# A change to a kernel

A Trainium2 kernel in Tile. Each change is traced through the code before it is run; then its result is given, and at the end why.

## The inputs

From the reference program:

~~~python
D_MODEL = 2048
BATCH = 1
SEQ = 512
DEPTH = 2
EPS = 1e-6
GRID_W = 64
HEAD_DIM = 128
ATTN_HEADS = D_MODEL // 256
KV_HEADS = max(1, ATTN_HEADS // 4)
ATTN_WIDTH = ATTN_HEADS * HEAD_DIM
KV_WIDTH = KV_HEADS * HEAD_DIM
Q_BLOCK = 128
ROPE_THETA = 10000.0
ROPE_HALF = HEAD_DIM // 2
LRU_WIDTH = D_MODEL // 2
LRU_BLOCKS = 8
LRU_BLOCK = LRU_WIDTH // LRU_BLOCKS
LRU_C = 8.0
CONV_W = 4
CONV_PAD = (2, 1)
EVEN_IN = ATTN_WIDTH + 2 * KV_WIDTH + ATTN_WIDTH + 2 * LRU_WIDTH
EVEN_MIX = ATTN_WIDTH + LRU_WIDTH
MLSTM_HEADS = 8
MLSTM_V_DIM = D_MODEL // MLSTM_HEADS
MLSTM_QK_DIM = MLSTM_V_DIM // 2
MLSTM_WIDTH = MLSTM_HEADS * MLSTM_V_DIM
MLSTM_QK_WIDTH = MLSTM_HEADS * MLSTM_QK_DIM
MLSTM_CHUNK = 128
N_GATE_SETS = 4
ODD_IN = 2 * MLSTM_QK_WIDTH + 3 * MLSTM_WIDTH + N_GATE_SETS * MLSTM_HEADS
N_EVEN = (DEPTH + 1) // 2
N_ODD = DEPTH // 2
kernel_name = 'hybrid_gqa_rglru_mlstm_encoder'
~~~

The reference program's inputs, by name, type and shape:

~~~text
x: float32 [1, 512, 2048]
norm_gain: float32 [2, 2048]
final_gain: float32 [2048]
even_w_in: float32 [1, 2048, 4608]
even_w_out: float32 [1, 2048, 2048]
q_norm_gain: float32 [1, 128]
k_norm_gain: float32 [1, 128]
conv_w: float32 [1, 4, 1024]
conv_b: float32 [1, 1024]
lru_wa: float32 [1, 2, 8, 128, 128]
lru_ba: float32 [1, 2, 1024]
lru_wx: float32 [1, 2, 8, 128, 128]
lru_bx: float32 [1, 2, 1024]
lru_lambda: float32 [1, 2, 1024]
odd_w_in: float32 [1, 2048, 8224]
odd_gate_bias: float32 [1, 4, 8]
odd_norm_gain: float32 [1, 2048]
odd_w_out: float32 [1, 2048, 2048]
~~~

## The kernel

This version passes the check below. Parts that the changes do not touch are left out, as marked.

~~~python
from collections import deque
from contextlib import ExitStack
import numpy as np
import concourse.bacc as bacc
import concourse.bass as bass
import concourse.tile as tile
from concourse import mybir
from concourse.bass_utils import run_bass_kernel_spmd
F32 = mybir.dt.float32
F32R = mybir.dt.float32r
I32 = mybir.dt.int32
AF = mybir.ActivationFunctionType
ALU = mybir.AluOpType
AX = mybir.AxisListType
P = 128
S = 512
D = 2048
NT = S // P
KT = D // P
NCH = KT // 2
EPS = 1e-6
# ... lines 22 to 31 stand in the diff
        mem = bass.MemoryType
        ent = ctx.enter_context
# ... lines 34 to 39 stand in the diff
        self.dp = ent(tc.tile_pool(name="dram", bufs=1, space=mem.DRAM))
        self.lanes = [deque(), deque()]
        self.uid = 0
    def name(self, s):
        self.uid += 1
        return f"{s}{self.uid}"
    def slot(self, s, dt=F32):
# ... lines 47 to 54 stand in the diff
        return self.cp.tile(shape, dt, tag=s, name=s)
    def add(self, lane, gen):
        self.lanes[lane].append(gen)
    def pump(self, lane, n=1):
        q = self.lanes[lane]
        while n > 0 and q:
            try:
                next(q[0])
                n -= 1
            except StopIteration:
                q.popleft()
    def drain_until(self, lane, cond):
        while not cond():
            assert self.lanes[lane], "nothing left to wait for"
            self.pump(lane)
# ... lines 70 to 81 left out
    def mean_rsqrt(self, dst, ssq, width, n):
        ms = self.small(n, f"ms{n}", 2)
        self.nc.vector.tensor_scalar(out=ms, in0=ssq, scalar1=1.0 / width, scalar2=EPS,
                                     op0=ALU.mult, op1=ALU.add)
        self.rsqrt(dst, ms, n)
        return ms
# ... lines 88 to 92 left out
        nc.scalar.activation(e, ab, AF.Exp, scale=-1.0)
# ... lines 94 to 103 left out
    def split(self, h, l, x):
        self.nc.scalar.copy(h, x)
        self.nc.vector.tensor_sub(l, x, h.bitcast(F32))
    def mm(self, out, a, b, start, stop):
# ... lines 108 to 113 stand in the diff
        self.mm(out, al, bh, start=False, stop=stop)
# ... lines 115 to 124 stand in the diff
        self.r2 = self.const([P, NT], "r2")
        self.r2s = self.const([P, NT], "r2s")
        self.ms2 = self.const([P, NT], "ms2")
        self.lamc = self.const([P, 16], "lamc")
        self.lamn = self.const([P, 16], "lamn")
        self.masks = self.const([P, 2, P], "masks")
# ... lines 131 to 136 left out
    def emit_load(self, i):
        if i >= len(self.steps):
            return
        g, c = self.steps[i]
        if g.get("ld"):
            g["ld"](c)
        raw = self.wp.tile([P, 2, 512], F32, tag="raw", name=self.name("raw"))
        self.nc.sync.dma_start(out=raw, in_=self.w_chunk(g, c))
        self.raw[i] = raw
# ... lines 146 to 151 left out
        raw = self.raw.pop(i)
# ... lines 153 to 155 left out
            wh = self.wp.tile([P, 2, 512], F32R, tag="wh", name=self.name("wh"))
            wl = self.wp.tile([P, 2, 512], F32R, tag="wl", name=self.name("wl"))
        self.split(wh, wl, raw)
        self.wsp[i] = (wh, wl)
    def bulk_mm(self, g, ps, xs, ws, b, c):
        (xh, xl), (wh, wl) = xs, ws
        f = slice(b * P, (b + 1) * P)
        for j in range(2):
            st = c == 0 and j == 0
            sp = c == NCH - 1 and j == 1
            if g["lay"] == "T":
                self.mm3(ps, wh[:, j, f], wl[:, j, f], xh[:, j, :], xl[:, j, :], st, sp)
            else:
                self.mm3(ps, xh[:, j, f], xl[:, j, f], wh[:, j, :], wl[:, j, :], st, sp)
    def run_steps(self, groups):
        self.steps = [(g, c) for g in groups for c in range(NCH)]
        self.raw, self.wsp = {}, {}
        for i in range(3):
            self.emit_load(i)
        for i in range(2):
            self.emit_split(i)
        i = 0
# ... lines 178 to 184 stand in the diff
                if not (g.get("next_res") and False):
                    self.emit_load(i + 3)
# ... lines 187 to 190 left out
                        g["ps"][b] = self.bank.tile([P, 512], F32, tag="bulk", name=self.name("bk"))
# ... lines 192 to 194 left out
                if c == NCH - 1:
                    for b in range(4):
                        g["evac"](b, g["ps"][b])
                    if g.get("after"):
                        g["after"]()
# ... lines 200 to 258 stand in the diff
        lam = self.pb[:, PB_LAM:PB_LAM + 16]
# ... lines 260 to 267 left out
        cs = self.slot2("ropecs")
# ... lines 269 to 271 left out
        gB = self.slot("ropeg")[:, 0:512].rearrange("p (g d) -> p g d", g=4)
# ... lines 273 to 281 left out
    def rope(self, out, x, which, tt, nh):
        nc = self.nc
# ... lines 284 to 290 stand in the diff
        for s in range(2):
# ... lines 292 to 294 left out
        nc.vector.tensor_mul(out.rearrange("p (h d) -> p h d", h=nh), x4,
                             tab[:, 0, tsl].unsqueeze(1).to_broadcast([P, nh, P]))
# ... lines 297 to 303 stand in the diff
        nc = self.nc
# ... lines 305 to 313 left out
    def k_gen(self):
        nc = self.nc
        ssq = self.small(8, "kssq", 1)
        for tt in range(NT):
# ... lines 318 to 321 left out
        self.kTh = self.slot2("kTh", F32R)
        self.kTl = self.slot2("kTl", F32R)
        kr = self.slot("kr")[:, 0:1024].rearrange("p (t f) -> p t f", t=NT)
        for tt in range(NT):
            self.rope(kr[:, tt, :], self.kraw[:, tt, :], 1, tt, 2)
            for h in range(2):
                nc.vector.tensor_scalar(out=kr[:, tt, h * P:(h + 1) * P], in0=kr[:, tt, h * P:(h + 1) * P],
# ... lines 329 to 339 stand in the diff
            if tt == 0:
                self.qraw[g] = [None] * NT
            if tt % 2 == 0:
                s = self.slot2("qraw")
                self.qraw[g][tt], self.qraw[g][tt + 1] = s[:, 0, :], s[:, 1, :]
            self.nc.scalar.activation(self.qraw[g][tt], ps, AF.Copy, scale=self.rcol[:, tt:tt + 1])
        return f
    def q_gen(self, g):
        nc = self.nc
        ssq = self.small(16, "qssq", 2)
        self.qT[g] = [None] * NT
        qr = [None] * NT
# ... lines 352 to 366 stand in the diff
                nc.vector.tensor_scalar(out=rq, in0=rq, scalar1=SCALE, scalar2=None, op0=ALU.mult)
            yield
    def attn_gen(self, g):
# ... lines 370 to 372 left out
        pn, pt = {}, {}
        for i in range(n + 4):
            j = i - 2
            if 0 <= j < n:
                hp, qt, e = units[j]
                if e == 0:
                    pt[hp, qt] = (self.slot("pth", F32R)[:, 0:1024].rearrange("p (j q) -> p j q", j=NT),
# ... lines 380 to 390 stand in the diff
                ph, pl = pt.pop((hp, qt))
                ps = self.psum("PV")
# ... lines 393 to 402 left out
            if i < n:
# ... lines 404 to 407 left out
                hs = slice(h * P, (h + 1) * P)
                self.mm3(ps, qT[:, 0, hs], qT[:, 1, hs], self.kTh[:, g, :], self.kTl[:, g, :])
                st = self.small(4, "att", 4)
                rq = self.rq[g][:, 4 * qt + h:4 * qt + h + 1]
# ... lines 412 to 422 stand in the diff
            nc = self.nc
# ... lines 424 to 429 left out
            if b % 2:
                self.gate_done.add(i)
                self.try_mix(i)
        return f
    def value_ready(self, i):
        self.value_done.add(i)
        self.try_mix(i)
    def try_mix(self, i):
        if i in self.gate_done and i in self.value_done:
            self.nc.vector.tensor_mul(self.mixv[i], self.mixv[i], self.gate.pop(i))
            self.mixed.add(i)
    def xlru_evac(self, g):
        def f(b, ps):
            nc = self.nc
            i = 2 * g + b // 2
            if b % 2 == 0:
                self.xpad[i] = self.slot("xpad").rearrange("p (j s) -> p j s", j=2)
                nc.gpsimd.memset(self.xpad[i][:, :, 0:2], 0.0)
                nc.gpsimd.memset(self.xpad[i][:, :, 514:516], 0.0)
            nc.vector.tensor_mul(self.xpad[i][:, b % 2, 2:514], ps, self.rB)
        return f
    def lru_gen(self, i):
        nc, pb, v = self.nc, self.pb, self.nc.vector
        xp = self.xpad[i]
        xc = self.slot2("xc")
        hl, wh, wl = [None] * 2, [None] * 2, [None] * 2
# ... lines 456 to 462 stand in the diff
                                 scale=pb[:, PB_CW + 4 * b:PB_CW + 4 * b + 1])
# ... lines 464 to 467 left out
            hl[j] = self.slot2("xchl", F32R)
            self.split(hl[j][:, 0, :], hl[j][:, 1, :], xc[:, j, :])
            ws = self.slot2("lws", F32R)
            self.split(ws[:, 0, :], ws[:, 1, :], w)
            wh[j], wl[j] = ws[:, 0, :], ws[:, 1, :]
            rr[j], ii[j] = self.slot2("lr"), self.slot2("li")
        def gates(j, d):
            b = 2 * i + j
            for gi, (dst, off) in enumerate(((rr, PB_BA), (ii, PB_BX))):
                ps = self.psum("lg")
                ws = slice((2 * gi + d) * P, (2 * gi + d + 1) * P)
                self.mm3(ps, wh[j][:, ws], wl[j][:, ws], hl[j][:, 0, :], hl[j][:, 1, :])
# ... lines 480 to 489 left out
        for d in range(2):
            nc.gpsimd.tensor_tensor(out=ii[0][:, d, :], in0=ii[0][:, d, :], in1=xc[:, 0, :], op=ALU.mult)
        yield
        gates(1, 1)
        tau = [self.slot2("ltau") for j in range(2)]
        e2 = [self.slot2("le2") for j in range(2)]
        for j in range(2):
            for d in range(2):
                c = 2 * (2 * i + j) + d
                nc.scalar.activation(tau[j][:, d, :], rr[j][:, d, :], AF.Tanh, scale=self.lamc[:, c:c + 1])
        for d in range(2):
            nc.gpsimd.tensor_tensor(out=ii[1][:, d, :], in0=ii[1][:, d, :], in1=xc[:, 1, :], op=ALU.mult)
        yield
        for j in range(2):
            for d in range(2):
                c = 2 * (2 * i + j) + d
                nc.scalar.activation(rr[j][:, d, :], rr[j][:, d, :], AF.Exp, scale=self.lamn[:, c:c + 1])
            nc.gpsimd.tensor_tensor(out=e2[j], in0=rr[j], in1=rr[j], op=ALU.mult)
        yield
        yield
        for j in range(2):
            v.scalar_tensor_tensor(out=tau[j], in0=e2[j], scalar=1.0, in1=tau[j], op0=ALU.add, op1=ALU.mult)
        for j in range(2):
            nc.scalar.activation(tau[j], tau[j], AF.Sqrt)
            nc.gpsimd.tensor_tensor(out=ii[j], in0=ii[j], in1=tau[j], op=ALU.mult)
        yield
        yield
# ... lines 517 to 526 left out
    def mix_split(self, c):
        for ln in (0, 1):
            if c not in self.mixed:
                self.drain_until(ln, lambda: c in self.mixed or not self.lanes[ln])
# ... lines 531 to 613 stand in the diff
                                   in1=self.gbias, op0=ALU.mult, op1=ALU.add)
        f = self.small(64, "gf", 1)
        f4 = f.rearrange("p (t f) -> p t f", t=NT)
# ... lines 617 to 623 stand in the diff
            v.tensor_copy(il[:, 0, :, 32 * d:32 * d + 8], g[:, :, 8 * d:8 * d + 8])
# ... lines 625 to 650 left out
        nc.scalar.activation(em, em, AF.Exp, scale=-1.0)
# ... lines 652 to 656 left out
        cols = []
        for w in range(2):
            pt = self.psum("gC")
            for tt in range(NT):
# ... lines 661 to 673 stand in the diff
            t = self.slot2("qk", F32R)
            self.split(t[:, 0, :], t[:, 1, :], ps)
            self.qk[p, b] = t
# ... lines 677 to 690 left out
    def o_evac(self, p):
        def f(tt, ps):
            nc = self.nc
# ... lines 694 to 701 stand in the diff
                hs = slice(h * 256, (h + 1) * 256)
                nc.scalar.activation(s[:, hs], hb[:, hs], AF.Square,
                                     accum_out=self.ssqh[p][:, 2 * tt + h:2 * tt + h + 1])
# ... lines 705 to 708 left out
    def z_evac(self, p):
# ... lines 710 to 716 stand in the diff
                nc.vector.scalar_tensor_tensor(out=hb[:, hs], in0=hb[:, hs],
                                               scalar=self.rh[p][:, 2 * tt + h:2 * tt + h + 1],
                                               in1=s[:, hs], op0=ALU.mult, op1=ALU.mult)
# ... lines 720 to 722 left out
        hb = self.hfb.pop(p)
# ... lines 724 to 737 left out
    def need_h(self, p):
        if p not in self.h_done:
            self.drain_until(0, lambda: p in self.h_done)
# ... lines 741 to 744 left out
        nm, dg = self.slot2("nm"), self.slot2("dg")
# ... lines 746 to 809 left out
    def h_split(self, c):
        for ln in (0, 1):
            if c not in self.hT_stored:
                self.drain_until(ln, lambda: c in self.hT_stored or not self.lanes[ln])
        raw = self.slot2("hTr")
        self.nc.sync.dma_start(out=raw, in_=self.hTd[2 * c * P:(2 * c + 2) * P, :]
# ... lines 816 to 889 stand in the diff
                add(0, self.q_gen(g))
                add(0, self.attn_gen(g))
            return f
        def after_lru(g):
            def f():
                add(1, self.lru_gen(2 * g))
                add(1, self.lru_gen(2 * g + 1))
            return f
        L = [grp(w1, 2560 + 512 * g, "T", x1, self.xlru_evac(g), after=after_lru(g)) for g in range(2)]
        Q = [grp(w1, 512 * g, "tok", x1, self.q_evac(g), after=after_q(g)) for g in range(2)]
# ... lines 900 to 918 stand in the diff
                add(0, self.head_gen(p, 0))
                add(0, self.head_gen(p, 1))
# ... lines 921 to 923 left out
        O = [grp(w2, 4096 + 512 * p, "tok", x2, self.o_evac(p)) for p in range(4)]
        Z = [grp(w2, 6144 + 512 * p, "tok", x2, self.z_evac(p), after=lambda p=p: add(1, self.hT_gen(p)))
# ... lines 926 to 933 stand in the diff
            lo = g["wqk"]
            w = self.a["odd_w_in"][2 * c * P:(2 * c + 2) * P, :]
            return [w[:, l:l + 256].rearrange("(j p) f -> p j f", p=P) for l in lo]
        return super().w_chunk(g, c)
# ... lines 938 to 955 stand in the diff
            b.build()
# ... lines 957 to 959 left out
    half = 64
# ... lines 961 to 968 left out
def kernel(**inputs):
    i = {k: np.asarray(v) for k, v in inputs.items()}
    x = i["x"][0]
    def cols(v):
        return v.reshape(-1, P).T
    def cols2(v):
        return v.reshape(2, 8, P).transpose(2, 1, 0).reshape(P, 16)
# ... lines 976 to 982 stand in the diff
    rc, rs = _rope_tables()
# ... lines 984 to 990 stand in the diff
        "masks": masks,
        "gate_bias": np.ascontiguousarray(i["odd_gate_bias"][0].reshape(32)),
        "rope_c": rc,
# ... lines 994 to 1000 stand in the diff
        "odd_w_out": np.ascontiguousarray(i["odd_w_out"][0]),
# ... lines 1002 to 1005 stand in the diff
~~~

## The check

Each version is built for the chip and then run in the instruction-level simulator with its race detector on. The run must end, and the outputs must be finite and agree with the reference within bounds. A version can fail by a data race, a semaphore race, a deadlock, NaN or inf, wrong values, a read of memory that it has not written, or a refusal by the build. The simulator fills memory that was never written with NaN and refuses most reads of bytes that still belong to an earlier tile. Tile gives a tile its slot at its first write; tiles of one tag take their slots in the order in which the code first writes them, while other ready work may be reordered; a deadlock over slots is found when the kernel is built.

## Change 1, to the kernel above

~~~diff
--- before.py
+++ after.py
@@ -22,10 +22,11 @@
 SCALE = 128 ** -0.5
 NEG = -1e30
 SLOT = 1032
-NSLOT = 40
+NSLOT = 36
 PB_BA, PB_BX, PB_LAM, PB_CW, PB_CB = 0, 16, 32, 48, 80
 PB_G1, PB_G2, PB_GN = 88, 104, 120
-PB_COLS = 136
+PB_GF = 136
+PB_COLS = 152
 class Builder:
     def __init__(self, ctx, tc, a):
         self.tc, self.nc, self.a = tc, tc.nc, a
@@ -34,6 +35,7 @@
         self.cp = ent(tc.tile_pool(name="const", bufs=1))
         self.wp = ent(tc.tile_pool(name="wts", bufs=3))
         self.sp = ent(tc.tile_pool(name="slots", bufs=NSLOT))
+        self.hp = ent(tc.tile_pool(name="halves", bufs=8))
         self.mp = ent(tc.tile_pool(name="small", bufs=4))
         self.bank = ent(tc.tile_pool(name="bulk", bufs=4, space=mem.PSUM))
         self.aux = ent(tc.tile_pool(name="aux", bufs=4, space=mem.PSUM))
@@ -47,8 +49,10 @@
         return self.sp.tile([P, SLOT], dt, tag="slot", name=self.name(s))
     def slot2(self, s, dt=F32):
         return self.slot(s, dt)[:, 0:1024].rearrange("p (a b) -> p a b", a=2)
-    def psum(self, s):
-        return self.aux.tile([P, 512], F32, tag="aux", name=self.name(s))
+    def half(self, s, dt=F32):
+        return self.hp.tile([P, 512], dt, tag="half", name=self.name(s))
+    def psum(self, s, dt=F32):
+        return self.aux.tile([P, 512], dt, tag="aux", name=self.name(s))
     def small(self, n, s, bufs=4):
         return self.mp.tile([P, n], F32, tag=f"sm_{s}", name=self.name(s), bufs=bufs)
     def const(self, shape, s, dt=F32):
@@ -108,6 +112,14 @@
         self.nc.tensor.matmul(out, a, b, start=start, stop=stop)
     def tr(self, out, x, ident):
         self.nc.tensor.transpose(out, x, ident)
+    def tr_split(self, oh, ol, xh, xl, view=None):
+        for src, dst, eng in ((xh, oh, self.nc.scalar.copy), (xl, ol, self.nc.vector.tensor_copy)):
+            ps = self.psum("tr", F32R)
+            for i in range(4):
+                c = slice(i * P, (i + 1) * P)
+                self.tr(ps[:, c], src[:, c], self.identr)
+            ps = ps.bitcast(F32)
+            eng(dst, ps if view is None else view(ps))
     def mm3(self, out, ah, al, bh, bl, start=True, stop=True):
         self.mm(out, ah, bh, start=start, stop=False)
         self.mm(out, ah, bl, start=False, stop=False)
@@ -115,10 +127,12 @@
     def load_consts(self):
         nc, a = self.nc, self.a
         self.ident = self.const([P, P], "ident")
+        self.identr = self.const([P, P], "identr", F32R)
         self.pb = self.const([P, PB_COLS], "pb")
         nc.scalar.dma_start(out=self.pb, in_=a["params"])
         nc.scalar.dma_start(out=self.ident, in_=a["ident"])
-        self.ones = self.const([P, 2], "ones")
+        nc.vector.tensor_copy(self.identr, self.ident)
+        self.ones = self.const([P, P], "ones")
         nc.gpsimd.memset(self.ones, 1.0)
         self.rcol = self.const([P, NT], "rcol")
         self.rB = self.const([P, S], "rB")
@@ -178,7 +192,7 @@
         for g in groups:
             g["ps"] = [None] * 4
             if g.get("resident"):
-                self.run_resident(g, i)
+                self.run_last(g, i)
                 i += NCH
                 continue
             for c in range(NCH):
@@ -200,59 +214,57 @@
                     self.pump(0)
                 self.pump(1)
                 i += 1
-    def run_resident(self, g, i0):
-        for c in range(2, NCH):
-            self.emit_load(i0 + c + 1)
-            self.emit_split(i0 + c)
-        for b in range(4):
-            ps = self.bank.tile([P, 512], F32, tag="bulk", name=self.name("bk"))
-            for c in range(NCH):
-                self.bulk_mm(g, ps, g["x"](c), self.wsp[i0 + c], b, c)
-                if c % 3 == 2:
-                    self.pump(0)
-            g["evac"](b, ps)
 class Layer1(Builder):
-    def start_x(self):
-        nc, a = self.nc, self.a
-        self.x1h, self.x1l = [], []
-        self.xraw = {}
-    def x1_load(self, c):
-        t = self.slot2("xr")
-        self.nc.sync.dma_start(
-            out=t, in_=self.a["xT"][2 * c * P:(2 * c + 2) * P, :].rearrange("(j p) s -> p j s", p=P))
-        self.xraw[c] = t
-    def x1_split(self, c):
+    def x_load(self, src):
+        def f(c):
+            t = self.slot2("xr")
+            self.nc.sync.dma_start(
+                out=t, in_=src[2 * c * P:(2 * c + 2) * P, :].rearrange("(j p) s -> p j s", p=P))
+            self.xraw[c] = t
+        return f
+    def x_split(self, c, lst, goff):
         nc = self.nc
         raw = self.xraw.pop(c)
-        h, l = self.slot2("x1h", F32R), self.slot2("x1l", F32R)
+        h, l = self.slot2("xh", F32R), self.slot2("xl", F32R)
         for j in range(2):
             k = 2 * c + j
-            gcol = self.pb[:, PB_G1 + k:PB_G1 + k + 1]
+            gcol = self.pb[:, goff + k:goff + k + 1]
             nc.scalar.activation(h[:, j, :], raw[:, j, :], AF.Copy, scale=gcol)
             nc.vector.scalar_tensor_tensor(out=l[:, j, :], in0=raw[:, j, :], scalar=gcol,
                                            in1=h[:, j, :].bitcast(F32), op0=ALU.mult, op1=ALU.subtract)
-        self.x1h.append(h)
-        self.x1l.append(l)
+        lst.append((h, l))
         for j in range(2):
-            nc.scalar.activation(raw[:, j, :], raw[:, j, :], AF.Square)
-            if c == 0 and j == 0:
-                self.acc1 = self.slot("acc1")[:, 0:S]
-                nc.gpsimd.tensor_copy(self.acc1, raw[:, 0, :])
-            else:
-                nc.gpsimd.tensor_tensor(out=self.acc1, in0=self.acc1, in1=raw[:, j, :], op=ALU.add)
+            self.square_acc(raw[:, j, :], raw[:, j, :], c == 0 and j == 0)
+    def square_acc(self, sq, x, first):
+        self.nc.scalar.activation(sq, x, AF.Square)
+        if first:
+            self.acc = self.half("acc")
+            self.nc.gpsimd.tensor_copy(self.acc, sq)
+        else:
+            self.nc.gpsimd.tensor_tensor(out=self.acc, in0=self.acc, in1=sq, op=ALU.add)
+    def row_rsqrt(self, dst, tiles):
+        n = len(tiles)
+        pc = self.psum("stc")
+        for i, tt in enumerate(tiles):
+            self.mm(pc[:, 2 * i:2 * i + 2], self.acc[:, tt * P:(tt + 1) * P], self.ones[:, 0:2],
+                    start=True, stop=True)
+        s = self.small(n, "rowss", 2)
+        self.nc.vector.tensor_copy(s, pc[:, 0:2 * n:2])
+        return self.mean_rsqrt(dst, s, D, n)
     def stats_gen(self):
         nc = self.nc
-        pc = self.psum("stc")
-        for tt in range(NT):
-            self.mm(pc[:, 2 * tt:2 * tt + 2], self.acc1[:, tt * P:(tt + 1) * P], self.ones, start=True, stop=True)
-        s = self.small(NT, "ssqs", 1)
-        nc.vector.tensor_copy(s, pc[:, 0:2 * NT:2])
-        self.mean_rsqrt(self.rcol, s, D, NT)
+        self.row_rsqrt(self.rcol, range(NT))
         scr = self.dp.tile([NT, P], F32, tag="rscr", name="rscr")
         nc.sync.dma_start(out=scr.rearrange("t p -> p t"), in_=self.rcol)
         nc.sync.dma_start(out=self.rB.rearrange("p (t q) -> p t q", t=NT), in_=scr.partition_broadcast(P))
         yield
         self.rope_tables()
+        yield
+    def stats2_gen(self):
+        v = self.nc.vector
+        ms = self.row_rsqrt(self.r2, range(NT))
+        v.tensor_mul(self.ms2, ms, self.r2)
+        v.tensor_scalar(out=self.r2s, in0=self.r2, scalar1=SCALE, scalar2=None, op0=ALU.mult)
         yield
     def lam_prep(self):
         nc = self.nc
@@ -284,7 +296,7 @@
         tab = self.rtab[which]
         tsl = slice(tt * P, (tt + 1) * P)
         x4 = x.rearrange("p (h d) -> p h d", h=nh)
-        tmp = self.slot("ropet")[:, 0:nh * P]
+        tmp = self.half("ropet")[:, 0:nh * P]
         xs = x.rearrange("p (h c s i) -> p h c s i", h=nh, c=2, s=2)
         ts = tmp.rearrange("p (h c s i) -> p h c s i", h=nh, c=2, s=2)
         ss = tab[:, 1, tsl].rearrange("p (c s i) -> p c s i", c=2, s=2)
@@ -297,7 +309,7 @@
         nc.vector.tensor_add(out, out, tmp)
     def tile_sumsq(self, dst, x, nh):
         nc = self.nc
-        sq = self.slot("sqt")[:, 0:nh * P]
+        sq = self.half("sqt")[:, 0:nh * P]
         nc.scalar.activation(sq, x, AF.Square)
         nc.vector.tensor_reduce(out=dst, in_=sq.rearrange("p (h d) -> p h d", h=nh), op=ALU.add, axis=AX.X)
     def kv_evac(self, tt, ps):
@@ -329,11 +341,15 @@
                                         scalar1=rk[:, 2 * tt + h:2 * tt + h + 1], scalar2=None, op0=ALU.mult)
             if tt % 2:
                 yield
-        for h in range(2):
-            ps = self.psum("kT")
-            for tt in range(NT):
-                self.tr(ps[:, tt * P:(tt + 1) * P], kr[:, tt, h * P:(h + 1) * P], self.ident)
-            self.split(self.kTh[:, h, :], self.kTl[:, h, :], ps)
+        ks = [self.slot("krs", F32R)[:, 0:1024].rearrange("p (t f) -> p t f", t=NT) for _ in range(2)]
+        self.split(ks[0], ks[1], kr)
+        for tp in range(2):
+            ts = slice(2 * tp * P, (2 * tp + 2) * P)
+            self.tr_split(self.kTh[:, :, ts].rearrange("p h (t q) -> p t h q", t=2),
+                          self.kTl[:, :, ts].rearrange("p h (t q) -> p t h q", t=2),
+                          ks[0][:, 2 * tp:2 * tp + 2, :].rearrange("p t f -> p (t f)"),
+                          ks[1][:, 2 * tp:2 * tp + 2, :].rearrange("p t f -> p (t f)"),
+                          lambda ps: ps.rearrange("p (t h q) -> p t h q", t=2, h=2))
         yield
     def q_evac(self, g):
         def f(tt, ps):
@@ -352,15 +368,14 @@
         for tt in range(NT + 1):
             if tt > 0:
                 u = tt - 1
-                ps = self.psum("qT")
-                for h in range(4):
-                    self.tr(ps[:, h * P:(h + 1) * P], qr[u][:, h * P:(h + 1) * P], self.ident)
                 self.qT[g][u] = self.slot2("qT", F32R)
-                self.split(self.qT[g][u][:, 0, :], self.qT[g][u][:, 1, :], ps)
+                self.tr_split(self.qT[g][u][:, 0, :], self.qT[g][u][:, 1, :], qr[u][0], qr[u][1])
             if tt < NT:
                 self.tile_sumsq(ssq[:, 4 * tt:4 * tt + 4], self.qraw[g][tt], 4)
-                qr[tt] = self.slot("qr")[:, 0:512]
-                self.rope(qr[tt], self.qraw[g][tt], 0, tt, 4)
+                qf = self.half("qf")
+                self.rope(qf, self.qraw[g][tt], 0, tt, 4)
+                qr[tt] = self.half("qrh", F32R), self.half("qrl", F32R)
+                self.split(qr[tt][0], qr[tt][1], qf)
             if tt == NT - 1:
                 rq = self.rq[g]
                 self.mean_rsqrt(rq, ssq, P, 16)
@@ -380,11 +395,9 @@
                                   self.slot("ptl", F32R)[:, 0:1024].rearrange("p (j q) -> p j q", j=NT))
                 ph, pl = pt[hp, qt]
                 pm = pn.pop(j)
-                ps = self.psum("PT")
-                for kt in range(NT):
-                    self.tr(ps[:, kt * P:(kt + 1) * P], pm[:, kt * P:(kt + 1) * P], self.ident)
-                v = ps.rearrange("p (j q) -> p j q", j=NT)
-                self.split(ph[:, :, e * P:(e + 1) * P], pl[:, :, e * P:(e + 1) * P], v)
+                es = slice(e * P, (e + 1) * P)
+                self.tr_split(ph[:, :, es], pl[:, :, es], pm[0], pm[1],
+                              lambda ps: ps.rearrange("p (j q) -> p j q", j=NT))
             j = i - 3
             if 0 <= j < n and units[j][2] == 1:
                 hp, qt, e = units[j]
@@ -412,11 +425,14 @@
                 nc.vector.reduce_max(out=st[:, 0:1], in_=ps, axis=AX.X)
                 nc.vector.tensor_scalar(out=st[:, 1:2], in0=st[:, 0:1], scalar1=rq, scalar2=-1.0,
                                         op0=ALU.mult, op1=ALU.mult)
-                pm = self.slot("pm")[:, 0:512]
+                pm = self.half("pm")
                 nc.scalar.activation(pm, ps, AF.Exp, bias=st[:, 1:2], scale=rq, accum_out=st[:, 2:3])
                 nc.vector.reciprocal(st[:, 3:4], st[:, 2:3])
-                nc.vector.tensor_scalar(out=pm, in0=pm, scalar1=st[:, 3:4], scalar2=None, op0=ALU.mult)
-                pn[i] = pm
+                pr = self.slot2("pr", F32R)
+                nc.scalar.activation(pr[:, 0, :], pm, AF.Copy, scale=st[:, 3:4])
+                nc.vector.scalar_tensor_tensor(out=pr[:, 1, :], in0=pm, scalar=st[:, 3:4],
+                                               in1=pr[:, 0, :].bitcast(F32), op0=ALU.mult, op1=ALU.subtract)
+                pn[i] = pr[:, 0, :], pr[:, 1, :]
             yield
     def gate_evac(self, base):
         def f(b, ps):
@@ -456,7 +472,7 @@
         rr, ii = [None] * 2, [None] * 2
         def conv(j):
             b = 2 * i + j
-            w = slot = self.slot("lwr")[:, 0:512]
+            w = self.half("lwr")
             nc.sync.dma_start(out=w, in_=self.a["lru_w"][b])
             nc.scalar.activation(xc[:, j, :], xp[:, j, 0:512], AF.Identity,
                                  bias=pb[:, PB_CB + b:PB_CB + b + 1],
@@ -531,83 +547,57 @@
         assert c in self.mixed
         h, l = self.slot2("mh", F32R), self.slot2("ml", F32R)
         self.split(h, l, self.mixv.pop(c))
-        self.mh.append(h)
-        self.ml.append(l)
-    def xres_load(self, fg, src):
-        ts = []
-        for half in range(2):
-            t = self.slot2("xres")
-            self.nc.sync.dma_start(
-                out=t, in_=src[2 * half * P:(2 * half + 2) * P, fg * 512:(fg + 1) * 512]
-                .rearrange("(t p) f -> p t f", p=P))
-            ts += [t[:, 0, :], t[:, 1, :]]
-        return ts
-    def out1_pre(self, fg):
+        self.ms.append((h, l))
+    def out_pre(self, fg, first, src):
         def f(c):
             if fg == 0:
-                self.mix_split(c)
-            if c == 6:
-                self.xres[fg] = self.xres_load(fg, self.a["x"])
+                first(c)
+            if c == 4:
+                for i in (2 * fg, 2 * fg + 1):
+                    t = self.slot2("xres")
+                    self.nc.sync.dma_start(
+                        out=t, in_=src[2 * i * P:(2 * i + 2) * P, :].rearrange("(j p) s -> p j s", p=P))
+                    self.xres[i] = t
         return f
     def out1_evac(self, fg):
-        def f(tt, ps):
-            nc = self.nc
-            x2 = self.xres[fg][tt]
-            nc.vector.tensor_add(x2, x2, ps)
-            sq = self.slot("sq2")[:, 0:512]
-            nc.scalar.activation(sq, x2, AF.Square, accum_out=self.ssq2[:, 4 * tt + fg:4 * tt + fg + 1])
+        def f(b, ps):
+            i = 2 * fg + b // 2
+            t = self.xres[i]
+            self.nc.vector.tensor_add(t[:, b % 2, :], t[:, b % 2, :], ps)
+            if b % 2:
+                self.nc.sync.dma_start(
+                    out=self.x2d[2 * i * P:(2 * i + 2) * P, :].rearrange("(j p) s -> p j s", p=P), in_=t)
+                self.xres.pop(i)
         return f
-    def out1_gen(self, fg):
-        nc = self.nc
-        x2 = self.xres.pop(fg)
-        for j in range(4):
-            k = 4 * fg + j
-            ps = self.psum("xT")
-            for tt in range(NT):
-                self.tr(ps[:, tt * P:(tt + 1) * P], x2[tt][:, j * P:(j + 1) * P], self.ident)
-            if j % 2 == 0:
-                self.x2h.append(self.slot2("x2h", F32R))
-                self.x2l.append(self.slot2("x2l", F32R))
-            h, l = self.x2h[k // 2][:, j % 2, :], self.x2l[k // 2][:, j % 2, :]
-            gcol = self.pb[:, PB_G2 + k:PB_G2 + k + 1]
-            nc.scalar.activation(h, ps, AF.Copy, scale=gcol)
-            nc.vector.scalar_tensor_tensor(out=l, in0=ps, scalar=gcol, in1=h.bitcast(F32),
-                                           op0=ALU.mult, op1=ALU.subtract)
-            if j == 1:
-                for tt in range(NT):
-                    nc.sync.dma_start(out=self.x2d[tt * P:(tt + 1) * P, fg * 512:(fg + 1) * 512], in_=x2[tt])
-            if j % 2:
-                yield
-        if fg == 3:
-            s = self.small(NT, "ssqs2", 1)
-            nc.vector.tensor_reduce(out=s, in_=self.ssq2.rearrange("p (t f) -> p t f", f=4),
-                                    op=ALU.add, axis=AX.X)
-            ms = self.mean_rsqrt(self.r2, s, D, NT)
-            nc.vector.tensor_mul(self.ms2, ms, self.r2)
-            nc.vector.tensor_scalar(out=self.r2s, in0=self.r2, scalar1=SCALE, scalar2=None, op0=ALU.mult)
-            yield
 class Layer2(Layer1):
     def gates_load(self):
         nc = self.nc
-        raw = self.slot("wgr")[:, 0:512].rearrange("p (k f) -> p k f", k=KT)
+        raw = self.half("wgr").rearrange("p (k f) -> p k f", k=KT)
         nc.sync.dma_start(out=raw, in_=self.a["odd_w_in"][:, 8192:8224].rearrange("(k p) f -> p k f", p=P))
-        self.wg = self.slot("wg", F32R)[:, 0:1024].rearrange("p (k f) -> p k f", k=KT)
-        self.split(self.wg[:, :, 0:32], self.wg[:, :, 32:64], raw)
+        self.wg = []
+        for i in range(2):
+            w = self.slot("wg", F32R)[:, 0:1024].rearrange("p (k f) -> p k f", k=8)
+            nc.gpsimd.memset(w[:, :, 64:128].bitcast(F32), 0.0)
+            self.split(w[:, :, 0:32], w[:, :, 32:64], raw[:, 8 * i:8 * i + 8, :])
+            self.wg.append(w)
     def gates_gen(self):
         nc, v = self.nc, self.nc.vector
         ps = self.psum("gt")
+        for k in range(KT):
+            xh, xl = self.x2s[k // 2]
+            self.mm(ps, self.wg[k // 8][:, k % 8, :], xh[:, k % 2, :], start=k == 0, stop=False)
+            self.mm(ps, self.wg[k // 8][:, k % 8, :], xl[:, k % 2, :], start=False, stop=k == KT - 1)
+            if k % 4 == 3:
+                yield
+        gt = self.half("gtT")
+        nc.scalar.copy(gt[0:64], ps[0:64, :])
+        yield
+        ps = self.psum("gt")
         for tt in range(NT):
-            ts = slice(tt * P, (tt + 1) * P)
-            o = ps[:, tt * 64:(tt + 1) * 64]
-            for k in range(KT):
-                self.mm(o, self.x2h[k // 2][:, k % 2, ts], self.wg[:, k, :], start=k == 0, stop=False)
-                self.mm(o, self.x2l[k // 2][:, k % 2, ts], self.wg[:, k, :], start=False,
-                                 stop=k == KT - 1)
-            if tt == 1:
-                yield
-        raw = self.slot("gtr")[:, 0:256].rearrange("p (t f) -> p t f", t=NT)
+            self.tr(ps[:, tt * 64:(tt + 1) * 64], gt[0:64, tt * P:(tt + 1) * P], self.ident[0:64, 0:64])
+        raw = self.half("gtr")[:, 0:256].rearrange("p (t f) -> p t f", t=NT)
         nc.scalar.copy(raw, ps[:, 0:256].rearrange("p (t f) -> p t f", t=NT))
-        g = self.slot("gts")[:, 0:128].rearrange("p (t f) -> p t f", t=NT)
+        g = self.half("gts")[:, 0:128].rearrange("p (t f) -> p t f", t=NT)
         v.tensor_add(g, raw[:, :, 0:32], raw[:, :, 32:64])
         for tt in range(NT):
             v.scalar_tensor_tensor(out=g[:, tt, :], in0=g[:, tt, :], scalar=self.r2[:, tt:tt + 1],
@@ -617,7 +607,7 @@
         v.tensor_copy(f4, g[:, :, 16:32])
         lp = self.log1p_exp_neg_abs(f, 64)
         v.scalar_tensor_tensor(out=f, in0=f, scalar=0.0, in1=lp, op0=ALU.min, op1=ALU.subtract)
-        pad = self.slot("gpad")
+        pad = self.half("gpad")
         nc.gpsimd.memset(pad, 0.0)
         il = pad[:, 0:512].rearrange("p (w t f) -> p w t f", w=2, t=NT)
         for d in range(2):
@@ -661,13 +651,12 @@
                 self.tr(pt[:, tt * 64:(tt + 1) * 64], am[0:64, w, tt * P:(tt + 1) * P],
                                     self.ident[0:64, 0:64])
             cols.append(pt)
-        self.acol = self.const([P, NT, 64], "acol")
-        self.ecol = self.const([P, NT, 64], "ecol")
-        nc.scalar.copy(self.acol, cols[0][:, 0:256].rearrange("p (t f) -> p t f", t=NT))
+        self.acol = self.const([P, NT, 40], "acol")
+        self.ecol = self.const([P, NT, 40], "ecol")
+        nc.scalar.copy(self.acol, cols[0][:, 0:256].rearrange("p (t f) -> p t f", t=NT)[:, :, 0:40])
         for tt in range(NT):
-            v.tensor_scalar(out=self.ecol[:, tt, :], in0=cols[1][:, tt * 64:(tt + 1) * 64],
+            v.tensor_scalar(out=self.ecol[:, tt, :], in0=cols[1][:, tt * 64:tt * 64 + 40],
                             scalar1=self.ms2[:, tt:tt + 1], scalar2=None, op0=ALU.mult)
-        self.gates_ready = True
         yield
     def qk_evac(self, p):
         def f(b, ps):
@@ -694,8 +683,8 @@
             if tt == 0:
                 self.need_h(p)
                 self.ssqh[p] = self.small(8, "ssqh", 2)
-            hb = self.hfb[p][:, tt // 2, (tt % 2), :] if False else self.hfb[p][tt // 2][:, tt % 2, :]
-            s = self.slot("sig")[:, 0:512]
+            hb = self.hfb[p][tt // 2][:, tt % 2, :]
+            s = self.half("sig")
             nc.scalar.activation(s, ps, AF.Sigmoid, scale=self.r2[:, tt:tt + 1])
             nc.vector.tensor_mul(hb, hb, s)
             for h in range(2):
@@ -710,7 +699,7 @@
         def f(tt, ps):
             nc = self.nc
             hb = self.hfb[p][tt // 2][:, tt % 2, :]
-            s = self.slot("slz")[:, 0:512]
+            s = self.half("slz")
             nc.scalar.activation(s, ps, AF.Silu, scale=self.r2[:, tt:tt + 1])
             for h in range(2):
                 hs = slice(h * 256, (h + 1) * 256)
@@ -816,74 +805,99 @@
                                .rearrange("(j p) s -> p j s", p=P))
         h, l = self.slot2("hh", F32R), self.slot2("hl", F32R)
         self.split(h, l, raw)
-        self.hh.append(h)
-        self.hl.append(l)
-    def out2_pre(self, fg):
-        def f(c):
-            if fg == 0:
-                self.h_split(c)
-            if c == 6 and fg < 3 or c == 2 and fg == 3:
-                self.xres[fg] = self.xres_load(fg, self.x2d)
-            if fg == 2 and c == 2:
-                self.gB = [self.slot2("gB") for _ in range(2)]
-                for i in range(2):
-                    self.nc.sync.dma_start(out=self.gB[i].rearrange("p a b -> p (a b)"),
-                                           in_=self.a["final_gain"][i * 1024:(i + 1) * 1024].partition_broadcast(P))
+        self.hs.append((h, l))
+    def out2_evac(self, fg):
+        def f(b, ps):
+            i = 2 * fg + b // 2
+            self.out2_add(4 * fg + b, slice(0, S), ps)
+            for j in range(2):
+                k = 2 * i + j
+                if b % 2:
+                    self.nc.gpsimd.tensor_scalar(out=self.xres[i][:, j, :], in0=self.xres[i][:, j, :],
+                                                 scalar1=self.pb[:, PB_GF + k:PB_GF + k + 1], scalar2=1.0,
+                                                 op0=ALU.mult, op1=ALU.mult)
         return f
-    def out2_evac(self, fg):
-        def f(tt, ps):
-            nc = self.nc
-            x3 = self.xres[fg][tt]
-            nc.vector.tensor_add(x3, x3, ps)
-            sq = self.slot("sq3")[:, 0:512]
-            nc.scalar.activation(sq, x3, AF.Square, accum_out=self.ssq3[:, 4 * tt + fg:4 * tt + fg + 1])
-            if fg < 3:
-                return
-            s = self.small(1, "ssqs3", 2)
-            nc.vector.tensor_reduce(out=s, in_=self.ssq3[:, 4 * tt:4 * tt + 4], op=ALU.add, axis=AX.X)
-            r = self.small(1, "r3", 2)
-            self.mean_rsqrt(r, s, D, 1)
-            for g in range(4):
-                xg = self.xres[g][tt]
-                nc.vector.scalar_tensor_tensor(out=xg, in0=xg, scalar=r, in1=self.gB[g // 2][:, g % 2, :],
-                                               op0=ALU.mult, op1=ALU.mult)
-                nc.sync.dma_start(out=self.a["out"][tt * P:(tt + 1) * P, g * 512:(g + 1) * 512], in_=xg)
-        return f
+    def out2_add(self, k, cs, ps):
+        x3 = self.xres[k // 2][:, k % 2, cs]
+        self.nc.vector.tensor_add(x3, x3, ps)
+        sq = self.half("sq3")[:, cs]
+        self.nc.scalar.activation(sq, x3, AF.Square)
+        if k == 0:
+            self.acc = self.half("acc3")
+            self.nc.gpsimd.tensor_copy(self.acc[:, cs], sq)
+        else:
+            eng = self.nc.vector if k >= 12 else self.nc.gpsimd
+            eng.tensor_tensor(out=self.acc[:, cs], in0=self.acc[:, cs], in1=sq, op=ALU.add)
+    def run_last(self, g, i0):
+        nc = self.nc
+        for c in range(2, NCH):
+            self.emit_load(i0 + c + 1)
+            self.emit_split(i0 + c)
+        for hf in range(2):
+            cs = slice(hf * 256, (hf + 1) * 256)
+            for b in range(4):
+                ps = self.bank.tile([P, 512], F32, tag="bulk", name=self.name("bk"))
+                f = slice(b * P, (b + 1) * P)
+                for c in range(NCH):
+                    (xh, xl), (wh, wl) = g["x"](c), self.wsp[i0 + c]
+                    for j in range(2):
+                        self.mm3(ps[:, 0:256], wh[:, j, f], wl[:, j, f], xh[:, j, cs], xl[:, j, cs],
+                                 c == 0 and j == 0, c == NCH - 1 and j == 1)
+                    if c % 4 == 3:
+                        self.pump(0)
+                self.out2_add(12 + b, cs, ps[:, 0:256])
+            r = self.small(2, "r3", 2)
+            self.row_rsqrt(r, (2 * hf, 2 * hf + 1))
+            dg = self.half("diag")[:, 0:256]
+            for i in range(2):
+                nc.vector.tensor_scalar(out=dg[:, i * P:(i + 1) * P], in0=self.ident, scalar1=r[:, i:i + 1],
+                                        scalar2=None, op0=ALU.mult)
+            pr = self.psum("rB")
+            self.mm(pr[:, 0:256], self.ones, dg, start=True, stop=True)
+            rb = self.half("rb3")[:, 0:256]
+            nc.scalar.copy(rb, pr[:, 0:256])
+            for i in (6, 7, 0, 1, 2, 3, 4, 5):
+                for j in range(2):
+                    k = 2 * i + j
+                    x3 = self.xres[i][:, j, cs]
+                    if k >= 12:
+                        nc.vector.scalar_tensor_tensor(out=x3, in0=x3, scalar=self.pb[:, PB_GF + k:PB_GF + k + 1],
+                                                       in1=rb, op0=ALU.mult, op1=ALU.mult)
+                    else:
+                        eng = nc.gpsimd if j and i % 2 else nc.vector
+                        eng.tensor_tensor(out=x3, in0=x3, in1=rb, op=ALU.mult)
+                (nc.sync if i % 2 else nc.scalar).dma_start(
+                    out=self.a["out"][2 * i * P:(2 * i + 2) * P, cs].rearrange("(j p) s -> p j s", p=P),
+                    in_=self.xres[i][:, :, cs])
     def build(self):
         a = self.a
         self.qraw, self.qT, self.xpad, self.gate, self.mixv = {}, {}, {}, {}, {}
         self.gate_done, self.value_done, self.mixed = set(), set(), set()
-        self.xres, self.mh, self.ml, self.x2h, self.x2l = {}, [], [], [], []
+        self.xres, self.xraw, self.x1s, self.x2s, self.ms, self.hs = {}, {}, [], [], [], []
         self.qk, self.v2, self.hfb, self.ssqh, self.rh = {}, {}, {}, {}, {}
-        self.h_done, self.hT_stored, self.hh, self.hl = set(), set(), [], []
-        self.gates_ready = False
+        self.h_done, self.hT_stored = set(), set()
         self.rq = [self.const([P, 16], f"rq{g}") for g in range(2)]
-        self.ssq2 = self.const([P, 16], "ssq2")
-        self.ssq3 = self.const([P, 16], "ssq3")
-        self.x2d = self.dp.tile([S, D], F32, tag="x2d", name="x2d")
+        self.x2d = self.dp.tile([D, S], F32, tag="x2d", name="x2d")
         self.hTd = self.dp.tile([D, S], F32, tag="hTd", name="hTd")
-        self.start_x()
         self.load_consts()
         w1, wo1, w2, wo2 = a["even_w_in"], a["even_w_out"], a["odd_w_in"], a["odd_w_out"]
         def grp(w, lo, lay, x, evac, **kw):
             return dict(w=w[:, lo:lo + 512], lay=lay, x=x, evac=evac, **kw)
-        def x1(c):
-            return self.x1h[c], self.x1l[c]
-        def mx(c):
-            return self.mh[c], self.ml[c]
-        def x2(c):
-            self.drain_until(0, lambda: len(self.x2h) > c and True)
-            return self.x2h[c], self.x2l[c]
-        def hx(c):
-            return self.hh[c], self.hl[c]
         def kv_pre(c):
-            self.x1_split(c)
+            self.x_split(c, self.x1s, PB_G1)
             if c == 4:
                 self.lam_prep()
             if c == NCH - 1:
                 add(0, self.stats_gen())
+        def qk_pre(c):
+            self.x_split(c, self.x2s, PB_G2)
+            if c == NCH - 1:
+                add(0, self.stats2_gen())
+                add(0, self.gates_gen())
+        x1, x2 = self.x1s.__getitem__, self.x2s.__getitem__
+        mx, hx = self.ms.__getitem__, self.hs.__getitem__
         add = self.add
-        groups = [grp(w1, 1024, "tok", x1, self.kv_evac, pre=kv_pre, ld=self.x1_load,
+        groups = [grp(w1, 1024, "tok", x1, self.kv_evac, pre=kv_pre, ld=self.x_load(a["xT"]),
                       after=lambda: add(0, self.k_gen()))]
         def after_q(g):
             def f():
@@ -900,19 +914,14 @@
         GA = [grp(w1, 1536 + 512 * g, "T", x1, self.gate_evac(2 * g)) for g in range(2)]
         GL = [grp(w1, 3584 + 512 * g, "T", x1, self.gate_evac(4 + 2 * g)) for g in range(2)]
         groups += [Q[0], L[0], L[1], Q[1], GL[0], GL[1], GA[0], GA[1]]
-        def after_out1(fg):
-            def f():
-                add(0, self.out1_gen(fg))
-                if fg == 2:
-                    self.gates_load()
-                if fg == 3:
-                    add(0, self.gates_gen())
-            return f
-        groups += [grp(wo1, 512 * f, "tok", mx, self.out1_evac(f), pre=self.out1_pre(f), after=after_out1(f))
+        groups += [grp(wo1, 512 * f, "T", mx, self.out1_evac(f), pre=self.out_pre(f, self.mix_split, a["xT"]))
                    for f in range(4)]
+        groups[-2]["after"] = self.gates_load
         def qkw(p):
             g = grp(w2, 0, "T", x2, self.qk_evac(p))
             g["wqk"] = (256 * p, 1024 + 256 * p)
+            if p == 0:
+                g["pre"], g["ld"] = qk_pre, self.x_load(self.x2d)
             return g
         def after_v(p):
             def f():
@@ -926,8 +935,8 @@
              for p in range(4)]
         groups += [QK[0], V[0], QK[1], V[1], O[0], Z[0], QK[2], V[2], O[1], Z[1], QK[3], V[3],
                    O[2], Z[2], O[3], Z[3]]
-        groups += [grp(wo2, 512 * f, "tok", hx, self.out2_evac(f), pre=self.out2_pre(f), resident=f == 3)
-                   for f in range(4)]
+        groups += [grp(wo2, 512 * f, "T", hx, self.out2_evac(f), pre=self.out_pre(f, self.h_split, self.x2d),
+                       resident=f == 3) for f in range(4)]
         self.run_steps(groups)
     def w_chunk(self, g, c):
         if "wqk" in g:
@@ -938,18 +947,20 @@
     def emit_load(self, i):
         if i < len(self.steps) and "wqk" in self.steps[i][0]:
             g, c = self.steps[i]
+            if g.get("ld"):
+                g["ld"](c)
             raw = self.wp.tile([P, 2, 512], F32, tag="raw", name=self.name("raw"))
             for j, ap in enumerate(self.w_chunk(g, c)):
                 self.nc.sync.dma_start(out=raw[:, :, 256 * j:256 * j + 256], in_=ap)
             self.raw[i] = raw
         else:
             super().emit_load(i)
-_INS = ("x", "xT", "params", "ident", "masks", "gate_bias", "rope_c", "rope_s", "qk_gain", "lru_w",
-        "final_gain", "even_w_in", "even_w_out", "odd_w_in", "odd_w_out")
+_INS = ("xT", "params", "ident", "masks", "gate_bias", "rope_c", "rope_s", "qk_gain", "lru_w",
+        "even_w_in", "even_w_out", "odd_w_in", "odd_w_out")
 def _build(arrays):
     nc = bacc.Bacc("TRN2", target_bir_lowering=False, num_devices=1)
     a = {n: nc.dram_tensor(f"in_{n}_dram", arrays[n].shape, F32, kind="ExternalInput").ap() for n in _INS}
-    a["out"] = nc.dram_tensor("out_dram", (S, D), F32, kind="ExternalOutput").ap()
+    a["out"] = nc.dram_tensor("out_dram", (D, S), F32, kind="ExternalOutput").ap()
     with tile.TileContext(nc) as tc:
         with ExitStack() as ctx:
             b = Layer2(ctx, tc, a)
@@ -976,7 +987,8 @@
     params = np.concatenate(
         [cols2(i["lru_ba"][0]), cols2(i["lru_bx"][0]), cols2(i["lru_lambda"][0]),
          i["conv_w"][0].reshape(4, 8, P).transpose(2, 1, 0).reshape(P, 32), cols(i["conv_b"][0]),
-         cols(i["norm_gain"][0]), cols(i["norm_gain"][1]), cols(i["odd_norm_gain"][0])], axis=1)
+         cols(i["norm_gain"][0]), cols(i["norm_gain"][1]), cols(i["odd_norm_gain"][0]),
+         cols(i["final_gain"])], axis=1)
     s = np.arange(P)
     masks = np.stack([np.where(s[:, None] <= s[None, :], 0.0, NEG),
                       np.where(s[:, None] >= s[None, :], 0.0, NEG)]).astype(np.float32)
@@ -984,7 +996,6 @@
     gq, gk = i["q_norm_gain"][0], i["k_norm_gain"][0]
     lw = np.concatenate([i["lru_wa"][0], i["lru_wx"][0]], axis=0)
     arrays = {
-        "x": np.ascontiguousarray(x),
         "xT": np.ascontiguousarray(x.T),
         "params": np.ascontiguousarray(params),
         "ident": np.eye(P, dtype=np.float32),
@@ -994,7 +1005,6 @@
         "rope_s": rs,
         "qk_gain": np.ascontiguousarray(np.stack([gq, _swap(gq), gk, _swap(gk)])),
         "lru_w": np.ascontiguousarray(lw.transpose(1, 2, 0, 3).reshape(8, P, 512)),
-        "final_gain": np.ascontiguousarray(i["final_gain"]),
         "even_w_in": np.ascontiguousarray(i["even_w_in"][0]),
         "even_w_out": np.ascontiguousarray(i["even_w_out"][0]),
         "odd_w_in": np.ascontiguousarray(i["odd_w_in"][0]),
@@ -1002,4 +1012,4 @@
     }
     nc = _build(arrays)
     res = run_bass_kernel_spmd(nc, [{f"in_{n}_dram": arrays[n] for n in _INS}], core_ids=[0])
-    return res.results[0]["out_dram"].reshape(1, S, D)
+    return np.ascontiguousarray(res.results[0]["out_dram"].T).reshape(1, S, D)
~~~

### Trace

1. Hunks in order.
- NSLOT 40→36; PB_COLS 152; new pool "halves", 8 × [P,512].
- `tr_split`: two F32R aux banks, transposed against the new `identr`; `ones` becomes [P,P].
- `run_resident`→`run_last`; `x_load`, `x_split`, `square_acc`, `row_rsqrt`, `stats2_gen`, with `acc` in tag "half".
- ropet, sqt, qf/qrh/qrl, pm, lwr, wgr, gtr, gts, gpad, sig, slz move to "half"; `pr` and `krs` are new slots; k, q and P transposes use `tr_split`.
- out1/out2 go to layout "T"; `xres` is keyed 0..7; `x2d` and `out` become [D,S].
- Gates become transposed; `wg` is two zero-padded slots; `acol`/`ecol` shrink to 40 columns.
- QK[0] gains `pre` and `ld` from `x2d`; host side follows.

2. SBUF per partition. Slots: 36×4128 = 148608, down from 165120. Halves add 8×2048 = 16384, a net −128 B. Constants: identr +512, ones about +500, pb +64, acol/ecol −768, ssq2/ssq3 −128 or so. The net growth is about 100 B. The const and wts totals are left out, so the sum cannot be formed.

3. When is `x2d` read? `emit_load(i)` calls `g["ld"](c)` for step i, and the loop calls `self.emit_load(i + 3)`. Let out1 group fg=3 start at step i0. At its c=5, `emit_load(i0+8)` is QK[0] c=0 and loads rows 0:256. At c=6 it loads rows 256:512, at c=7 rows 512:768. Those are i=0,1,2, stored in the evacs of fg=0 and fg=1, which are already traced. Chunks 6 and 7 (fg=3's rows) load at QK[0] c=3 and c=4, after the fg=3 evac. Every store precedes its load in trace order, and `x2d` is a tile from `self.dp`, so Tile orders them. `xres` for out2 reads the same rows later still.

4. `xres` in `run_last`. `out2_add(12+b, …)` needs `xres[6]` and `xres[7]`, which `out_pre(3)` loads at `c == 4`. The removed `run_resident` contains no `g["pre"]` call, yet the old `out2_pre` had `c == 2 and fg == 3` for the resident group, whose evac read `self.xres[3]`. So the passing code did call `pre` with c=2 for that group from somewhere else. That place must be `emit_split` (lines 146 to 155, left out), which `run_resident` called for c=2..7. `run_last` keeps that loop, so c=4 is reached. With `pre` inside `emit_split`, step i splits step i+2. `qk_pre(0)` then runs at fg=3, c=6, and pops `xraw[0]`, loaded at c=5, so the key exists.

5. Key collision in `xres`? `out1_evac` pops i at odd b. The pre of fg+1 at c=4 falls in step c=2 of group fg+1, with different keys. out2 fills keys 0..7 and keeps them all. No key is overwritten while live.

6. Lifetime of `acc` in the 8-slot "half" tag. Layer 1: it is allocated at kv c=0 and read by `stats_gen`, queued at the c=7 pre. Few halves are taken in that window. Layer 2: it is allocated at `qk_pre(0)` and read in `stats2_gen`; `wgr` is released after its splits. `acc3` lives from k=0 to the end, beside transient sq3, diag and rb3, so seven slots rotate. In `out2_add`, `self.acc` for k=0 has `cs = slice(0, S)` and is fully written. In `run_last` each half adds k=12..15 before `row_rsqrt` reads tiles 2hf and 2hf+1. Squares are taken before the gain multiply: Tile orders the ScalarE read of x3 ahead of the GpSimd write.

7. Half pressure in `q_gen`. At trip tt, qr[tt−1] (2 halves) is consumed by `tr_split` first. Then sqt, qf, ropet, qrh and qrl are taken: 5 tiles, of which qrh and qrl survive the yield. Lane 1 adds lwr, released by its split. The peak in program order is at most about 7 of 8, and `pm` dies within its trip. No tile waits on a later-traced reader.

8. Slot pressure at 36. Layer 1 holds x1 (16 slots) through GA[1], as before. The `pr` tiles replace slot-sized `pm` one for one, and `krs` adds 2 briefly. acc1, qr, ropet, sqt and lwr leave the pool. During out1: 16 mix slots, up to 2 `xres`, 2 `wg`, and at the end 3 xr plus 4 xh/xl, which totals about 27. Previously x2h/x2l grew alongside mix. In `run_last`: 16 hs, 8 xres, and resident weights. Lines 153 to 155, which place those weights, are left out. If they use slots, 8 chunks × 2 = 16 gives 16+8+16 = 40 with everything live. The passing version held 16 + 8 xres + 2 gB + weights + sq3 within 40, so its weights took at most 13 slots. The wts pool holds 3 pairs, which suggests 5 or 6 chunks in slots, 10 or 12 tiles. The new need is then 24+10 = 34 or 24+12 = 36, with no other slot tile in `run_last`. That fits at 36, at the edge. The layer-1 peak with two `lru_gen` and attention cannot be counted, since it depends on left-out lines.

9. F32R transposes. `ps` is F32R, `src` is F32R and `identr` is F32R, so the dtypes match. The Trainium skill ("PSUM — Partial Sum Buffer") says transposes write the input dtype uncast, and that four transposes in one bank are fine because nothing accumulates. The element is 4 bytes, so the narrow-write warnings do not apply. ScalarE reads the h bank and VectorE reads the l bank, two different tiles. For k, source `(t f)` with f = (h d) gives blocks ordered t,h, matching the view `(t h q)`. The destination `p t h q` is only an engine output, so its strides are legal. For P, blocks are key tiles j, as before.

10. Gates. lhsT is `wg[k//8][:, k%8, :]`, [128,128], and rhs is [128,512]. Output rows 0:32 hold the high part, rows 32:64 the low part and rows 64:128 zero. One group runs across yields in a live aux bank that no other tile shares. Columns 64:128 of the F32R tile are written by `memset` through `.bitcast(F32)`. A matmul therefore reads as float32r bytes whose producer wrote float32. Every other printed F32R operand is written under F32R. Whether the build demands that, the Trainium skill does not say, so this stays open as a possible refusal. `gt[0:64]` is written and only `gt[0:64]` is read. `r2` comes from `stats2_gen`, queued earlier on lane 0.

11. Columns of `acol`/`ecol`. Data sits at `32*d : 32*d+8`, so the highest index is 39, inside 40. The readers in `head_gen` are left out. `gpad` uses columns 0:512, which is the size of a half.

12. Final scaling. `ones.T @ dg` gives rb[m, i·128+n] = r[n,i], the per-token factor on the free axis; both operands are F32. `row_rsqrt` writes disjoint two-column groups, each complete in one matmul. The gain is applied for k<12 in `out2_evac` and for k≥12 in the final operation, once each. GpSimd operands (`xres`, `rb`, `pb`) are all in SBUF. `ps[:, 0:256]` is written and read alike. `mean_rsqrt` with n=2 uses tag "ms2" through `small`, prefixed "sm_", distinct from the const `ms2`. "rowss" is sized to its largest tile. The internals of `rsqrt` are left out. The output is [D,S] and is transposed on the host.

13. Weighing. No fault is certain on the printed lines. The open risks are a build refusal of the float32r transpose or the bitcast `memset`, and a slot deadlock at 36. The riskiest new access is the read of `x2d` by `x_load`, closed by the stores in `out1_evac` preceding each load in trace order (step 3). A pass is forecast, with moderate confidence.

Verdict before the run: it passes the check (chance of passing: 57 in 100).

### Result

The version deadlocked.

~~~text
DeadlockException: Deadlock detected!
Tile le2529_2982 (needed by I-3051, InstTensorTensor from kernel.py::523) is waiting for a slot of tag 'slot' of pool 'slots' (bufs=36); all of that tag's slots are held by attn234_1385, attn342_1982, kTh92_581, kTl93_582, li480_2725, li493_2792, lr479_2724, lr492_2791, ltau527_2980, ltau528_2981, pr541_3032, qT441_2538, qT452_2594, qT464_2657, qT484_2744, vh75_517, vl76_518, xh12_128, xh18_146, xh28_192, xh34_234, xh45_301, xh51_343, xh56_383, xh7_113, xl13_129, xl19_147, xl29_193, xl35_235, xl46_302, xl52_344, xl57_384, xl8_114, xpad325_1905, y349_2011, y460_2632.
Tile tr561_3151 (needed by I-3152, InstMatmult from kernel.py::114) is waiting for a slot of tag 'aux' of pool 'aux' (bufs=4); all of that tag's slots are held by PV551_3087, tr549_3075, tr550_3081, tr560_3145.
Tile bk641_3584 (needed by I-3585, InstMatmult from kernel.py::112) is waiting for a slot of tag 'bulk' of pool 'bulk' (bufs=4); all of that tag's slots are held by bk534_2996, bk535_3003, bk542_3035, bk543_3042.
Tile wh654_3651 (needed by I-3653, InstTensorCopy from kernel.py::109) is waiting for a slot of tag 'wh' of pool 'wts' (bufs=3); all of that tag's slots are held by wh607_3409, wh623_3488, wh639_3580.
Tile raw681_3802 (needed by I-3803, InstDMACopy from kernel.py::158) is waiting for a slot of tag 'raw' of pool 'wts' (bufs=3); all of that tag's slots are held by raw638_3578, raw653_3649, raw672_3741.
If the tiles on a line above must be live at the same time, raise bufs= for their tag or give some of them another tag.
  line 1013, in kernel: nc = _build(arrays)
  line 964, in _build: with tile.TileContext(nc) as tc:
~~~

## Trying a fix

Step 8 of the trace left the layer-1 peak uncounted, and that is where the pool `slots` runs out. Its 36 holders are 16 xh/xl, kTh, kTl, vh, vl, four qT, two attn, two y, one xpad, two lr, two li, two ltau and pr541. `le2529`, the first of two `e2` tiles, is the 37th. pr541 cannot leave: its second transpose `tr561` needs an aux bank, while `tr549`, `tr550` and `PV551` likely wait to be copied into slots requested after `le2529`. The other lines follow from this one. `NSLOT = 36` set it off; `lru_gen` holds tau and e2 for both j at once. Two more slots alone would serve here, but likely not the last `lru_gen`, with more attn and y tiles. The repair is to lower that demand and return slots at almost no more SBUF.

~~~diff
--- before.py
+++ after.py
@@ -23,5 +23,5 @@
 NEG = -1e30
 SLOT = 1032
-NSLOT = 36
+NSLOT = 38
 PB_BA, PB_BX, PB_LAM, PB_CW, PB_CB = 0, 16, 32, 48, 80
 PB_G1, PB_G2, PB_GN = 88, 104, 120
@@ -36,5 +36,5 @@
         self.wp = ent(tc.tile_pool(name="wts", bufs=3))
         self.sp = ent(tc.tile_pool(name="slots", bufs=NSLOT))
-        self.hp = ent(tc.tile_pool(name="halves", bufs=8))
+        self.hp = ent(tc.tile_pool(name="halves", bufs=4))
         self.mp = ent(tc.tile_pool(name="small", bufs=4))
         self.bank = ent(tc.tile_pool(name="bulk", bufs=4, space=mem.PSUM))
@@ -510,23 +510,18 @@
         tau = [self.slot2("ltau") for j in range(2)]
         e2 = [self.slot2("le2") for j in range(2)]
+        for d in range(2):
+            nc.gpsimd.tensor_tensor(out=ii[1][:, d, :], in0=ii[1][:, d, :], in1=xc[:, 1, :], op=ALU.mult)
+        yield
         for j in range(2):
             for d in range(2):
                 c = 2 * (2 * i + j) + d
                 nc.scalar.activation(tau[j][:, d, :], rr[j][:, d, :], AF.Tanh, scale=self.lamc[:, c:c + 1])
-        for d in range(2):
-            nc.gpsimd.tensor_tensor(out=ii[1][:, d, :], in0=ii[1][:, d, :], in1=xc[:, 1, :], op=ALU.mult)
-        yield
-        for j in range(2):
-            for d in range(2):
-                c = 2 * (2 * i + j) + d
                 nc.scalar.activation(rr[j][:, d, :], rr[j][:, d, :], AF.Exp, scale=self.lamn[:, c:c + 1])
             nc.gpsimd.tensor_tensor(out=e2[j], in0=rr[j], in1=rr[j], op=ALU.mult)
-        yield
-        yield
-        for j in range(2):
             v.scalar_tensor_tensor(out=tau[j], in0=e2[j], scalar=1.0, in1=tau[j], op0=ALU.add, op1=ALU.mult)
-        for j in range(2):
             nc.scalar.activation(tau[j], tau[j], AF.Sqrt)
             nc.gpsimd.tensor_tensor(out=ii[j], in0=ii[j], in1=tau[j], op=ALU.mult)
+        yield
+        yield
         yield
         yield
~~~

Each j now finishes e2 in one trip, so the peak takes three slots there, both tau and one e2, instead of four: about 36 plus one `pr`, under 38. Slots and halves take 38 × 4128 + 4 × 2048 = 165056 bytes, 64 more than in the failing version. Risks: four halves may starve `q_gen` beside `lwr`, the space total is unseen, left-out lines may keep tau or e2 alive, and layer 2 may need more than 38 slots. The odds are about even. Chance of passing: 50 in 100.

The patched version passed the check.

The run confirms that the slots suffice after both mends: `e2` and `tau` handled one `j` at a time, and 38 slots beside four halves; neither mend was tested alone, and the patched version was not run on a chip. The patch cures the fault, giving up half of the new pool and the batching of `Sqrt` apart from `Tanh` and `Exp`. "Two more slots alone would serve here" is unproven, and so is the need to lower the demand as well. Which tile `tr561` reads is inferred from numbering, and the copy out of `PV551` stands in left-out lines.

## Why change 1 failed

The deciding rule is Tile's, given with the check: a tile takes its slot at its first write, and tiles of one tag are first written in code order. A later request therefore cannot overtake a blocked one, even if granting it would let a holder go. Before the change the same `lru_gen` lines ran with 40 slots. The 36 holders and the two `e2` tiles make 38, which 40 would hold at this point, though the new code was not run with 40.

On a chip. The build stops while the instructions are being ordered, so no program exists and nothing reaches a chip.

The trace in hindsight. Step 8 stopped at "The layer-1 peak with two `lru_gen` and attention cannot be counted". It credited "acc1, qr, ropet, sqt and lwr leave the pool" without checking lifetimes. All five are likely dead by the time `e2` is first written at the stall, so they did not offset the four lost slots there. A partial count could be had from the printed lines: x1, the keys, `qT` and the LRU tiles with both `e2` already make 30, before attention, the values and finished mixes are added.

"Two `lru_gen`" in step 8 is false: both are queued on lane 1 and `pump` advances only `q[0]`, so one runs at a time. Step 13 named a slot deadlock at 36, but the only tight count stood at `run_last`, and a pass was forecast.

The patched version keeps the bitcast `memset` of step 10 and the float32r transposes, and it builds, so the feared refusals did not come. It passes with four halves, so the peak of "about 7 of 8" in step 7 is not a minimum that the pool needs. Step 2's figures sum to about 50 B of growth, not about 100 B; that slip does not bear on the fault.

To carry over. When a change lowers `bufs` of a shared tag, count the holders at the busiest point, including values parked for a later group; if it also moves tiles to another pool, credit only the moved tiles that were live at that point. An uncounted peak after such a cut does not support a forecast of a pass.
